# Attention scores in split float32r: hi/lo transposed Q and K tiles, row-paired score matmuls, re-budgeted exponent buffers

A Trainium2 kernel in Tile, reviewed for correctness before it was run.

## The reference

~~~python
import math
import jax, jax.numpy as jnp
from jax import lax
import numpy as np
D_MODEL = 1024
BATCH = 1
SEQ = 512
DEPTH = 2
N_MIXERS = 2
N_ATTN_LAYERS = (DEPTH + 1) // 2
N_GMLP_LAYERS = DEPTH // 2
D_FF = 2816
DIFF_HEADS = 8
DIFF_HEAD_DIM = D_MODEL // DIFF_HEADS // 2
DIFF_V_DIM = 2 * DIFF_HEAD_DIM
DIFF_QK_WIDTH = DIFF_HEADS * 2 * DIFF_HEAD_DIM
DIFF_V_WIDTH = DIFF_HEADS * DIFF_V_DIM
Q_BLOCK = 128
GMLP_HALF = 2 * D_MODEL
GMLP_GROUPS = 8
GMLP_CHUNK = 128
RMS_EPS = 1e-6
LN_EPS = 1e-5
kernel_name = "hybrid_diffattn_chunked_sgu_macaron"
def _rmsnorm(x, g):
    xf = x.astype(jnp.float32)
    y = xf * lax.rsqrt(jnp.mean(xf * xf, axis=-1, keepdims=True) + RMS_EPS)
    return (y * g.astype(jnp.float32)).astype(x.dtype)
def _layernorm(x, g, b):
    xf = x.astype(jnp.float32)
    mu = jnp.mean(xf, axis=-1, keepdims=True)
    xc = xf - mu
    var = jnp.mean(xc * xc, axis=-1, keepdims=True)
    y = xc * lax.rsqrt(var + LN_EPS) * g.astype(jnp.float32) + b.astype(jnp.float32)
    return y.astype(x.dtype)
def _swiglu_ffn(x, w_gate_up, w_down):
    g, u = jnp.split(x @ w_gate_up, 2, axis=-1)
    return (jax.nn.silu(g) * u) @ w_down
def _lambda_init(layer_idx):
    return 0.8 - 0.6 * math.exp(-0.3 * layer_idx)
def _diff_attention(h, w_in, w_out, q_norm, k_norm, lq1, lk1, lq2, lk2, subln, lam_init):
    B, S, _ = h.shape
    H, d, dv = DIFF_HEADS, DIFF_HEAD_DIM, DIFF_V_DIM
    q, k, v = jnp.split(h @ w_in, [DIFF_QK_WIDTH, 2 * DIFF_QK_WIDTH], axis=-1)
    q = _rmsnorm(q.reshape(B, S, H, 2, d), q_norm) * (d ** -0.5)
    k = _rmsnorm(k.reshape(B, S, H, 2, d), k_norm)
    v = v.reshape(B, S, H, dv)
    lam = (jnp.exp(jnp.sum(lq1.astype(jnp.float32) * lk1.astype(jnp.float32)))
           - jnp.exp(jnp.sum(lq2.astype(jnp.float32) * lk2.astype(jnp.float32)))
           + lam_init)
    outs = []
    for i in range(S // Q_BLOCK):
        L = (i + 1) * Q_BLOCK
        q_blk = q[:, i * Q_BLOCK:L]
        s = jnp.einsum('bqhcd,bkhcd->bhcqk', q_blk, k[:, :L]).astype(jnp.float32)
        qpos = i * Q_BLOCK + jnp.arange(Q_BLOCK)
        kpos = jnp.arange(L)
        mask = kpos[None, :] <= qpos[:, None]
        p = jax.nn.softmax(jnp.where(mask, s, -jnp.inf), axis=-1)
        a = (p[:, :, 0] - lam * p[:, :, 1]).astype(v.dtype)
        outs.append(jnp.einsum('bhqk,bkhe->bqhe', a, v[:, :L]))
    o = jnp.concatenate(outs, axis=1)
    o = _rmsnorm(o, subln) * (1.0 - lam_init)
    return o.reshape(B, S, DIFF_V_WIDTH) @ w_out
def _chunked_sgu(h, w_in, b_in, ln_g, ln_b, w_s, b_s, w_out, b_out):
    B, S, _ = h.shape
    z = jax.nn.gelu(h @ w_in + b_in, approximate=False)
    u, v = jnp.split(z, 2, axis=-1)
    v = _layernorm(v, ln_g, ln_b)
    nc = S // GMLP_CHUNK
    gc = GMLP_HALF // GMLP_GROUPS
    v = v.reshape(B, nc, GMLP_CHUNK, GMLP_GROUPS, gc)
    causal = jnp.tril(jnp.ones((GMLP_CHUNK, GMLP_CHUNK), dtype=bool))
    w = jnp.where(causal, w_s, 0.0)
    s = jnp.einsum('gts,bnsgc->bntgc', w, v) + jnp.transpose(b_s)[None, None, :, :, None]
    gated = u * s.reshape(B, S, GMLP_HALF)
    return gated @ w_out + b_out
def setup_inputs(seed: int = 0) -> dict:
    key = jax.random.key(seed)
    ks = jax.random.split(key, 32)
    f32 = jnp.float32
    nrm = lambda k, shape, scale: jax.random.normal(k, shape, f32) * scale
    gain = lambda k, shape: 1.0 + 0.02 * jax.random.normal(k, shape, f32)
    NA, NG = N_ATTN_LAYERS, N_GMLP_LAYERS
    return {
        "x": jax.random.normal(ks[0], (BATCH, SEQ, D_MODEL), f32),
        "ffn1_norm": gain(ks[1], (DEPTH, D_MODEL)),
        "ffn1_w_gate_up": nrm(ks[2], (DEPTH, D_MODEL, 2 * D_FF), D_MODEL ** -0.5),
        "ffn1_w_down": nrm(ks[3], (DEPTH, D_FF, D_MODEL), D_FF ** -0.5),
        "mix_norm": gain(ks[4], (DEPTH, D_MODEL)),
        "ffn2_norm": gain(ks[5], (DEPTH, D_MODEL)),
        "ffn2_w_gate_up": nrm(ks[6], (DEPTH, D_MODEL, 2 * D_FF), D_MODEL ** -0.5),
        "ffn2_w_down": nrm(ks[7], (DEPTH, D_FF, D_MODEL), D_FF ** -0.5),
        "attn_w_in": nrm(ks[8], (NA, D_MODEL, 2 * DIFF_QK_WIDTH + DIFF_V_WIDTH), D_MODEL ** -0.5),
        "attn_w_out": nrm(ks[9], (NA, DIFF_V_WIDTH, D_MODEL), DIFF_V_WIDTH ** -0.5),
        "attn_q_norm": gain(ks[10], (NA, DIFF_HEAD_DIM)),
        "attn_k_norm": gain(ks[11], (NA, DIFF_HEAD_DIM)),
        "attn_lambda_q1": nrm(ks[12], (NA, DIFF_HEAD_DIM), 0.1),
        "attn_lambda_k1": nrm(ks[13], (NA, DIFF_HEAD_DIM), 0.1),
        "attn_lambda_q2": nrm(ks[14], (NA, DIFF_HEAD_DIM), 0.1),
        "attn_lambda_k2": nrm(ks[15], (NA, DIFF_HEAD_DIM), 0.1),
        "attn_subln": gain(ks[16], (NA, DIFF_V_DIM)),
        "gmlp_w_in": nrm(ks[17], (NG, D_MODEL, 2 * GMLP_HALF), D_MODEL ** -0.5),
        "gmlp_b_in": nrm(ks[18], (NG, 2 * GMLP_HALF), 0.02),
        "gmlp_ln_g": gain(ks[19], (NG, GMLP_HALF)),
        "gmlp_ln_b": nrm(ks[20], (NG, GMLP_HALF), 0.02),
        "gmlp_w_s": nrm(ks[21], (NG, GMLP_GROUPS, GMLP_CHUNK, GMLP_CHUNK), 0.5 * GMLP_CHUNK ** -0.5),
        "gmlp_b_s": gain(ks[22], (NG, GMLP_GROUPS, GMLP_CHUNK)),
        "gmlp_w_out": nrm(ks[23], (NG, GMLP_HALF, D_MODEL), GMLP_HALF ** -0.5),
        "gmlp_b_out": nrm(ks[24], (NG, D_MODEL), 0.02),
    }
def reference(x, ffn1_norm, ffn1_w_gate_up, ffn1_w_down, mix_norm, ffn2_norm, ffn2_w_gate_up,
              ffn2_w_down, attn_w_in, attn_w_out, attn_q_norm, attn_k_norm, attn_lambda_q1,
              attn_lambda_k1, attn_lambda_q2, attn_lambda_k2, attn_subln, gmlp_w_in, gmlp_b_in,
              gmlp_ln_g, gmlp_ln_b, gmlp_w_s, gmlp_b_s, gmlp_w_out, gmlp_b_out):
    for i in range(DEPTH):
        x = x + 0.5 * _swiglu_ffn(_rmsnorm(x, ffn1_norm[i]), ffn1_w_gate_up[i], ffn1_w_down[i])
        h = _rmsnorm(x, mix_norm[i])
        j = i // N_MIXERS
        if i % N_MIXERS == 0:
            x = x + _diff_attention(h, attn_w_in[j], attn_w_out[j], attn_q_norm[j], attn_k_norm[j],
                                    attn_lambda_q1[j], attn_lambda_k1[j], attn_lambda_q2[j],
                                    attn_lambda_k2[j], attn_subln[j], _lambda_init(i))
        else:
            x = x + _chunked_sgu(h, gmlp_w_in[j], gmlp_b_in[j], gmlp_ln_g[j], gmlp_ln_b[j],
                                 gmlp_w_s[j], gmlp_b_s[j], gmlp_w_out[j], gmlp_b_out[j])
        x = x + 0.5 * _swiglu_ffn(_rmsnorm(x, ffn2_norm[i]), ffn2_w_gate_up[i], ffn2_w_down[i])
    return x
_first_inputs = setup_inputs
def setup_inputs(seed=0):
    import zlib
    import numpy as np
    out = dict(_first_inputs(seed))
    spreads = {}
    factors = {'ffn1_norm': 4.045,
     'ffn2_norm': 6.298,
     'attn_q_norm': 3.806,
     'attn_k_norm': 4.125,
     'attn_lambda_q2': 8.0,
     'attn_subln': 13.327,
     'gmlp_b_in': 5.564,
     'gmlp_ln_g': 64.0,
     'gmlp_ln_b': 64.0,
     'gmlp_b_s': 52.304,
     'gmlp_b_out': 34.592}
    for name, (base, spread) in spreads.items():
        noise = np.random.default_rng([zlib.crc32(name.encode()), seed]).standard_normal(out[name].shape)
        drawn = base * np.exp(spread * noise) if base else spread * noise
        out[name] = __import__('jax').numpy.asarray(drawn.astype(out[name].dtype))
    for name, factor in factors.items():
        out[name] = (out[name] * factor).astype(out[name].dtype)
    return out
_narrow_inputs = setup_inputs
def setup_inputs(seed=0):
    out = dict(_narrow_inputs(seed))
    wider = {'gmlp_ln_g': 8.78, 'gmlp_ln_b': 8.38, 'gmlp_b_s': 3.73, 'gmlp_b_out': 3.74}
    for name, times in wider.items():
        mean = out[name].mean()
        out[name] = (mean + times * (out[name] - mean)).astype(out[name].dtype)
    return out
_drawn_inputs = setup_inputs
def setup_inputs(seed=0):
    import zlib
    import numpy as np
    out = dict(_drawn_inputs(seed))
    spreads = {}
    factors = {}
    for name, (base, spread) in spreads.items():
        noise = np.random.default_rng([zlib.crc32(name.encode()), seed]).standard_normal(out[name].shape)
        drawn = base * np.exp(spread * noise) if base else spread * noise
        out[name] = __import__('jax').numpy.asarray(drawn.astype(out[name].dtype))
    for name, factor in factors.items():
        out[name] = (out[name] * factor).astype(out[name].dtype)
    return out
~~~

## The kernel before

This version passed the check below.

~~~python
import math
from contextlib import ExitStack
import concourse.bass as bass
import concourse.tile as tile
from concourse import mybir
from concourse.masks import make_identity
from concourse._compat import with_exitstack
F32 = mybir.dt.float32
F32R = mybir.dt.float32r
BF16 = mybir.dt.bfloat16
I32 = mybir.dt.int32
AF = mybir.ActivationFunctionType
ALU = mybir.AluOpType
AX = mybir.AxisListType
P = 128
S = 512
NT = S // P
D = 1024
KT = D // P
FF = 2816
FT = FF // P
FH = FT // 2
H = 8
HD = 64
G = 8
RMS_EPS = 1e-6
LN_EPS = 1e-5
LAM_INIT = 0.8 - 0.6 * math.exp(-0.3 * 0)
MASK = -1e30
RSQRT_MAGIC = float(0x5F3759DF)
C_GAIN = 0
C_BOUT = 48
C_SUBLN = 56
C_QN = 57
C_KN = 58
C_BU = 59
C_LAM = 75
N_SMALL = C_LAM + 4 * HD
DOWN_CUT = 6
O_BUFS = 4
U_BUFS = 4
QK_BUFS = 5
BANKS = {"pp": 4, "ps": 3, "po": 1}
HOP = 0.2
END = "end"
@with_exitstack
def kernel_body(
    ctx: ExitStack,
    tc: tile.TileContext,
    xT: bass.AP,
    small: bass.AP,
    gate_up: bass.AP,
    down: bass.AP,
    w_qk: bass.AP,
    w_v: bass.AP,
    w_ao: bass.AP,
    w_gv: bass.AP,
    w_gu: bass.AP,
    w_go: bass.AP,
    w_s: bass.AP,
    b_s: bass.AP,
    b_in: bass.AP,
    ln_g: bass.AP,
    ln_b: bass.AP,
    out: bass.AP,
):
    nc = tc.nc
    const = ctx.enter_context(tc.tile_pool(name="const", bufs=1))
    acts = ctx.enter_context(tc.tile_pool(name="acts", bufs=1))
    wraw = ctx.enter_context(tc.tile_pool(name="wraw", bufs=2))
    wsplit = ctx.enter_context(tc.tile_pool(name="wsplit", bufs=5))
    stat = ctx.enter_context(tc.tile_pool(name="stat", bufs=2))
    psum = ctx.enter_context(tc.tile_pool(name="psum", bufs=8, space=bass.MemoryType.PSUM))
    def bank(name, tag="ps"):
        return psum.tile([P, 512], F32, tag=tag, name=name, bufs=BANKS[tag])
    sm = const.tile([P, N_SMALL], F32, name="sm")
    x = [acts.tile([P, S], F32, name=f"x{k}") for k in range(KT)]
    xh = [acts.tile([P, S], F32R, name=f"xh{k}") for k in range(KT)]
    xl = [acts.tile([P, S], F32R, name=f"xl{k}") for k in range(KT)]
    ident = const.tile([P, P], F32, name="ident")
    make_identity(nc, ident)
    ident_b = const.tile([P, P], BF16, name="ident_b")
    make_identity(nc, ident_b)
    mask_b = const.tile([P, P], BF16, name="mask_b")
    nc.gpsimd.memset(mask_b, 0.0)
    nc.gpsimd.affine_select(
        out=mask_b, in_=mask_b, compare_op=ALU.is_ge, fill=MASK, base=0,
        pattern=[[-1, P]], channel_multiplier=1,
    )
    ones = const.tile([P, P], F32, name="ones")
    nc.vector.memset(ones, 1.0)
    ones_r = const.tile([P, P], F32R, name="ones_r")
    nc.scalar.activation(ones_r, ones, AF.Copy)
    def f32(ap):
        return ap.bitcast(F32)
    def load(src, n, name):
        raw = wraw.tile([P, 2048], F32, tag="raw", name=name)
        nc.sync.dma_start(raw[:, :n], src)
        return raw
    def split(raw, lo, n, name):
        wh = wsplit.tile([P, 1024], F32R, tag="wh", name=name + "h")
        wl = wsplit.tile([P, 1024], F32R, tag="wl", name=name + "l")
        nc.scalar.activation(wh[:, :n], raw[:, lo:lo + n], AF.Copy)
        nc.vector.tensor_tensor(wl[:, :n], raw[:, lo:lo + n], f32(wh[:, :n]), op=ALU.subtract)
        return wh, wl
    def mm3(ps, sh, sl, mh, ml, start, stop):
        nc.tensor.matmul(ps, sh, mh, start=start, stop=False)
        nc.tensor.matmul(ps, sh, ml, start=False, stop=False)
        nc.tensor.matmul(ps, sl, mh, start=False, stop=stop)
    def rsqrt(v, n, name):
        y = stat.tile([P, n], F32, tag=f"rs_y{n}", name=name + "y")
        t = stat.tile([P, n], F32, tag=f"rs_t{n}", name=name + "t")
        nc.vector.tensor_scalar(
            y.bitcast(I32), v.bitcast(I32), -0.5, RSQRT_MAGIC, op0=ALU.mult, op1=ALU.add
        )
        for _ in range(3):
            nc.vector.tensor_tensor(t, y, y, op=ALU.mult)
            nc.vector.scalar_tensor_tensor(t, t, -0.5, v, op0=ALU.mult, op1=ALU.mult)
            nc.vector.scalar_tensor_tensor(y, t, 1.5, y, op0=ALU.add, op1=ALU.mult)
        return y
    class Norm:
        def __init__(self, layer, kind, name):
            self.g0 = C_GAIN + (layer * 3 + kind) * KT
            self.name = name
            self.acc = stat.tile([P, S], F32, tag="sqacc", name=name + "acc", bufs=1)
        def add(self, k):
            self.halves(k)
            self.square(k)
        def halves(self, k):
            g = sm[:, self.g0 + k:self.g0 + k + 1]
            nc.scalar.activation(xh[k], x[k], AF.Copy, scale=g)
            nc.vector.scalar_tensor_tensor(xl[k], x[k], g, f32(xh[k]), op0=ALU.mult, op1=ALU.subtract)
        def square(self, k):
            if k == 0:
                nc.scalar.activation(self.acc, x[k], AF.Square)
            else:
                sq = stat.tile([P, S], F32, tag="sq", name=f"{self.name}sq{k}")
                nc.scalar.activation(sq, x[k], AF.Square)
                nc.vector.tensor_tensor(self.acc, self.acc, sq, op=ALU.add)
        def rstd(self):
            ps = bank(self.name + "ss", "po")
            for n in range(NT):
                nc.tensor.matmul(
                    ps[:, n:n + 1], self.acc[:, n * P:(n + 1) * P], ones[:, 0:1], start=True, stop=True
                )
            v = stat.tile([P, NT], F32, tag="rs_v4", name=self.name + "v")
            nc.vector.tensor_scalar(v, ps[:, :NT], 1.0 / D, RMS_EPS, op0=ALU.mult, op1=ALU.add)
            return rsqrt(v, NT, self.name)
        def rows(self, r):
            rh = stat.tile([P, NT], F32R, tag="rh", name=self.name + "rh")
            rl = stat.tile([P, NT], F32, tag="rl", name=self.name + "rl")
            nc.vector.tensor_scalar(rh, r, 1.0, None, op0=ALU.mult)
            nc.vector.tensor_tensor(rl, r, f32(rh), op=ALU.subtract)
            ps = bank(self.name + "rb", "po")
            for part, half in ((f32(rh), "h"), (rl, "l")):
                dg = stat.tile([P, NT, P], F32R, tag="sq", name=f"{self.name}dg{half}")
                nc.vector.tensor_tensor(
                    dg,
                    ident.unsqueeze(1).broadcast_to([P, NT, P]),
                    part.unsqueeze(2).broadcast_to([P, NT, P]),
                    op=ALU.mult,
                )
                nc.tensor.matmul(
                    ps, ones_r, dg.rearrange("p a b -> p (a b)"), start=(half == "h"), stop=(half == "l")
                )
            rb = stat.tile([P, S], F32, tag="rb", name=self.name + "rbs", bufs=1)
            nc.scalar.activation(rb, ps, AF.Copy)
            return rb
    def begin(norm):
        raw = wraw.tile([P, 2048], F32, tag="raw", name="w0")
        cuts = [(0, 1), (1, 2), (2, 4), (4, 6), (6, 8)]
        for a, b in cuts:
            for k in range(a, b):
                nc.sync.dma_start(x[k], xT[k])
            nc.sync.dma_start(raw[:, a * 256:b * 256], gate_up[0, 0][:, a * 256:b * 256])
        nc.sync.dma_start(sm[:, C_BOUT:], small[:, C_BOUT:])
        parts = [
            [wsplit.tile([P, 1024], F32R, tag=t, name=f"w0{q}{t}") for t in ("wh", "wl")] for q in range(2)
        ]
        for a, b in cuts:
            wh, wl = parts[a // 4]
            src, dst = raw[:, a * 256:b * 256], slice(a % 4 * 256, (a % 4 + b - a) * 256)
            norm.halves(a)
            nc.scalar.activation(wh[:, dst], src, AF.Copy)
            nc.vector.tensor_tensor(wl[:, dst], src, f32(wh[:, dst]), op=ALU.subtract)
            for k in range(a + 1, b):
                norm.halves(k)
        for k in range(KT):
            norm.square(k)
        return parts
    def ffn(layer, which, norm, nxt):
        f = layer * 2 + which
        nm = f"f{f}"
        with ExitStack() as c:
            hp = c.enter_context(tc.tile_pool(name=nm + "h", bufs=1, reuse_waits="tile"))
            tp = c.enter_context(tc.tile_pool(name=nm + "t", bufs=2, reuse_waits="tile"))
            def gated(j, jj, ps):
                gt = tp.tile([P, S], F32, tag="gt", name=f"{nm}g{j}")
                nc.vector.tensor_tensor(gt, ps[0], rb, op=ALU.mult)
                nc.scalar.activation(gt, gt, AF.Silu)
                ut = tp.tile([P, S], F32, tag="ut", name=f"{nm}u{j}")
                nc.vector.tensor_tensor(ut, ps[1], rb, op=ALU.mult)
                nc.vector.tensor_tensor(ut, ut, gt, op=ALU.mult)
                a = hp.tile([P, S], F32R, tag=f"hh{jj}", name=f"{nm}hh{j}")
                b = hp.tile([P, S], F32R, tag=f"hl{jj}", name=f"{nm}hl{j}")
                nc.scalar.activation(a, ut, AF.Copy)
                nc.vector.tensor_tensor(b, ut, f32(a), op=ALU.subtract)
                hh.append(a)
                hl.append(b)
            first = which == 0 and layer == 0
            rb = None
            for half in range(2):
                hh, hl, late = [], [], []
                for jj in range(FH):
                    j = half * FH + jj
                    if first and j == 0:
                        parts = begin(norm)
                    else:
                        raw = load(gate_up[f, j], 2 * D, f"{nm}gu{j}")
                        parts = [split(raw, q * D, D, f"{nm}w{j}{q}") for q in range(2)]
                    ps = [bank(f"{nm}p{j}{u}", "ps" if first and j == 1 else "pp") for u in range(2)]
                    for k in range(KT):
                        wh, wl = parts[k // 4]
                        for u in range(2):
                            c0 = slice((k % 4 * 2 + u) * P, (k % 4 * 2 + u + 1) * P)
                            mm3(ps[u], wh[:, c0], wl[:, c0], xh[k], xl[k], k == 0, k == KT - 1)
                        if rb is None and jj == first:
                            if k == 3:
                                r = norm.rstd()
                            elif k == KT - 1:
                                rb = norm.rows(r)
                    late.append((j, jj, ps))
                    if rb is not None:
                        for unit in late:
                            gated(*unit)
                        late = []
                for m in range(KT):
                    raw = load(down[f, half, m], FH * P, f"{nm}d{half}{m}")
                    parts = [
                        split(raw, 0, DOWN_CUT * P, f"{nm}dw{half}{m}a"),
                        split(raw, DOWN_CUT * P, (FH - DOWN_CUT) * P, f"{nm}dw{half}{m}b"),
                    ]
                    pt = bank(f"{nm}dp{half}{m}", "pp")
                    for k in range(FH):
                        wh, wl = parts[k // DOWN_CUT]
                        c0 = slice((k % DOWN_CUT) * P, (k % DOWN_CUT + 1) * P)
                        mm3(pt, wh[:, c0], wl[:, c0], hh[k], hl[k], k == 0, k == FH - 1)
                    nc.vector.scalar_tensor_tensor(x[m], pt, 0.5, x[m], op0=ALU.mult, op1=ALU.add)
                    if half == 1:
                        if nxt is not None:
                            nxt.add(m)
                        else:
                            nc.sync.dma_start(out[m], x[m])
    class Weights:
        def __init__(self, srcs):
            self.srcs, self.raws, self.parts, self.ready = srcs, {}, {}, {}
        def fetch(self, i):
            if i < len(self.srcs) and i not in self.raws:
                self.raws[i] = load(self.srcs[i][1], 2048, f"{self.srcs[i][0]}r")
        def use(self, p):
            for q in range(p, p + 3):
                if q < 2 * len(self.srcs) and q not in self.parts:
                    self.fetch(q // 2)
                    self.parts[q] = split(self.raws[q // 2], q % 2 * 1024, 1024, f"{self.srcs[q // 2][0]}s{q % 2}")
                    self.ready[q] = yield 0, [("A", 0.95), ("D", 1.14)], False
            self.fetch((p + 2) // 2 + 1)
            yield 0, [], self.ready[p]
    def interleave(tasks):
        done, state, sent, now = {}, {}, {}, 0.0
        clock = {"A": 0.0, "D": 0.0}
        todo = list(tasks)
        while todo:
            best, first = None, None
            for task in todo:
                name, after, gen = task
                if any(d.lstrip("<") not in done for d in after):
                    continue
                at = max([state.get(name, 0.0)] + [done[d] for d in after if d[0] != "<"])
                if at <= now:
                    best = task
                    break
                if first is None or at < first:
                    first = at
            if best is None:
                now = first
                continue
            name, after, gen = best
            try:
                products, chain, wait = gen.send(sent.get(name))
            except StopIteration:
                done[name] = max(now, state.get(name, 0.0))
                todo.remove(best)
                continue
            now += products
            t = now
            for e, d in chain:
                t = max(t + HOP, clock[e]) + d
                clock[e] = t
            sent[name] = t
            if wait == END:
                done[name] = t + HOP
                todo.remove(best)
            else:
                state[name] = t + HOP if wait is True else max(now, wait or 0.0)
    def project(weights, p, nm, norm, rr, taken):
        ps = [bank(f"{nm}p{n}", "pp") for n in range(NT)]
        def products(k, n):
            wh, wl = weights.parts[p + k // 2]
            c0, t0 = slice(k % 2 * 512, (k % 2 + 1) * 512), slice(n * P, (n + 1) * P)
            mm3(ps[n], xh[k][:, t0], xl[k][:, t0], wh[:, c0], wl[:, c0], k == 0, k == KT - 1)
        for k in range(KT - 2):
            if k % 2 == 0:
                yield from weights.use(p + k // 2)
            for n in range(NT):
                products(k, n)
                if n % 2 == 1:
                    yield 1.3, [], False
        if not rr:
            rr["r"] = norm.rstd()
        yield from weights.use(p + 3)
        for n in range(NT):
            products(KT - 2, n)
            products(KT - 1, n)
            yield 1.3, taken(n, ps[n]), False
    def attention(norm, nxt):
        with ExitStack() as c:
            a2 = c.enter_context(tc.tile_pool(name="a2", bufs=2, reuse_waits="tile"))
            kg = const.tile([P, 1], F32, name="kg")
            nc.vector.tensor_scalar(
                kg, sm[:, C_KN:C_KN + 1], sm[:, C_QN:C_QN + 1], HD ** -0.5, op0=ALU.mult, op1=ALU.mult
            )
            sg = const.tile([P, 1], F32, name="sg")
            nc.vector.tensor_scalar(sg, sm[:, C_SUBLN:C_SUBLN + 1], 1.0 - LAM_INIT, None, op0=ALU.mult)
            lq = sm[:, C_LAM:C_LAM + 4 * HD].rearrange("p (a b d) -> p a b d", a=2, b=2)
            lp = const.tile([P, 2, HD], F32, name="lp")
            nc.vector.tensor_tensor(lp, lq[:, :, 0, :], lq[:, :, 1, :], op=ALU.mult)
            ls = const.tile([P, 2], F32, name="ls")
            nc.vector.reduce_sum(ls, lp, axis=AX.X)
            nc.scalar.activation(ls, ls, AF.Exp)
            nlam = const.tile([P, 1], F32, name="nlam")
            nc.vector.tensor_tensor(nlam, ls[:, 1:2], ls[:, 0:1], op=ALU.subtract)
            nc.vector.tensor_scalar(nlam, nlam, -LAM_INIT, None, op0=ALU.add)
            order = [("qk", 0), ("v", 0), ("qk", 1), ("qk", 2), ("qk", 3), ("v", 1)] + [("w", hp) for hp in range(4)]
            srcs, where = [], {}
            for w, i in order:
                where[w, i] = 2 * len(srcs)
                if w == "w":
                    srcs.append((f"aw{i}", w_ao[i]))
                else:
                    srcs += [(f"a{w}{i}{t}", (w_qk if w == "qk" else w_v)[i, t]) for t in range(2)]
            weights = Weights(srcs)
            rr = {}
            qks, ssqs, kts, rqs, vts, ocs, sms, es, ats, ons, outs = {}, {}, {}, {}, {}, {}, {}, {}, {}, {}, {}
            def qk_block(hp):
                nm = f"qk{hp}"
                ssqs[hp] = stat.tile([P, NT, 8], F32, tag="ssq", name=nm + "ssq")
                def taken(n, ps):
                    sq = stat.tile([P, S], F32, tag="sq", name=f"{nm}sq{n}")
                    nc.scalar.activation(sq, ps, AF.Square)
                    qks[hp, n] = a2.tile([P, 512], F32, tag="qk", name=f"{nm}n{n}", bufs=QK_BUFS)
                    nc.scalar.activation(qks[hp, n], ps, AF.Copy)
                    nc.vector.reduce_sum(ssqs[hp][:, n, :], sq.rearrange("p (g d) -> p g d", d=HD), axis=AX.X)
                    return [("A", 1.0), ("D", 0.6)]
                yield from project(weights, where["qk", hp], nm, norm, rr, taken)
            def v_block(b):
                vts[b] = a2.tile([P, NT, 512], F32, tag="vt", name=f"vt{b}", bufs=2)
                def taken(n, ps):
                    nc.scalar.activation(vts[b][:, n, :], ps, AF.Copy, scale=rr["r"][:, n:n + 1])
                    return [("A", 0.6)]
                yield from project(weights, where["v", b], f"v{b}", norm, rr, taken)
            def qk_norm(hp):
                nm = f"qk{hp}"
                if "r2" not in rr:
                    r2 = rr["r2"] = const.tile([P, NT], F32, name="r2")
                    nc.vector.tensor_tensor(r2, rr["r"], rr["r"], op=ALU.mult)
                    nc.vector.tensor_scalar(r2, r2, 1.0 / HD, None, op0=ALU.mult)
                rs = stat.tile([P, NT, 8], F32, tag="rsv", name=nm + "rsv")
                nc.vector.tensor_tensor(
                    rs, ssqs[hp], rr["r2"].unsqueeze(2).broadcast_to([P, NT, 8]), op=ALU.mult
                )
                rsf = rs.rearrange("p a b -> p (a b)")
                nc.vector.tensor_scalar(rsf, rsf, RMS_EPS, None, op0=ALU.add)
                y = rsqrt(rsf, NT * 8, nm)
                rq = rqs[hp] = a2.tile([P, NT, 8], F32, tag="rq", name=nm + "rq", bufs=3)
                nc.vector.tensor_tensor(
                    rq, y.rearrange("p (a b) -> p a b", b=8),
                    rr["r"].unsqueeze(2).broadcast_to([P, NT, 8]), op=ALU.mult,
                )
                yield 0, [("D", 2.8)], True
                for n in range(NT):
                    kk = qks[hp, n][:, 256:512].rearrange("p (g d) -> p g d", d=HD)
                    nc.vector.tensor_tensor(
                        kk, kk, rq[:, n, 4:8].unsqueeze(2).broadcast_to([P, 4, HD]), op=ALU.mult
                    )
                yield 0, [("D", 1.3)], END
            def qk_turn(hp):
                nm = f"qk{hp}"
                kts[hp] = {}
                for j in (0, 2, 1, 3):
                    pt = bank(f"{nm}t{j}")
                    for n in range(NT):
                        nc.tensor.transpose(pt[:, n * P:(n + 1) * P], qks[hp, n][:, j * P:(j + 1) * P], ident)
                    st = a2.tile([P, S], F32, tag=f"qkT{j}", name=f"{nm}T{j}", bufs=2)
                    if j < 2:
                        nc.scalar.activation(st, pt, AF.Copy)
                    else:
                        nc.scalar.activation(st, pt, AF.Copy, scale=kg)
                    kts[hp][j] = st
                    yield 0.44, [("A", 0.57)], END if j == 3 else False
            def scores(h, i):
                hp, hh, nm = h // 2, h % 2, f"a{h}"
                qT, kT, rq = kts[hp][hh], kts[hp][2 + hh], rqs[hp]
                if i == 0:
                    sms[h] = stat.tile([P, 2, NT], F32, tag="sums", name=nm + "sums", bufs=4)
                sums = sms[h]
                L = (i + 1) * P
                ee = []
                for cc in range(2):
                    c0 = slice(cc * HD, (cc + 1) * HD)
                    ps = bank(f"{nm}s{i}{cc}")
                    nc.tensor.matmul(ps[:, :L], qT[c0, i * P:L], kT[c0, :L], start=True, stop=False)
                    nc.tensor.matmul(ps[:, i * P:L], ident_b, mask_b, start=False, stop=True)
                    mx = stat.tile([P, 2], F32, tag="mx", name=f"{nm}m{i}{cc}", bufs=8)
                    nc.vector.reduce_max(mx[:, 0:1], ps[:, :L], axis=AX.X)
                    sc = rq[:, i, hh * 2 + cc:hh * 2 + cc + 1]
                    nc.vector.tensor_scalar(mx[:, 1:2], mx[:, 0:1], sc, -1.0, op0=ALU.mult, op1=ALU.mult)
                    e = a2.tile([P, L], F32, tag=f"e{cc}{i}", name=f"{nm}e{i}{cc}", bufs=2 - cc)
                    nc.scalar.activation(
                        e, ps[:, :L], AF.Exp, bias=mx[:, 1:2], scale=sc, accum_out=sums[:, cc, i:i + 1]
                    )
                    ee.append(e)
                cf = stat.tile([P, 1], F32, tag="cf", name=f"{nm}cf{i}", bufs=8)
                nc.vector.reciprocal(cf, sums[:, 1, i:i + 1])
                nc.vector.tensor_scalar(cf, cf, sums[:, 0, i:i + 1], nlam, op0=ALU.mult, op1=ALU.mult)
                nc.vector.scalar_tensor_tensor(ee[0], ee[1], cf, ee[0], op0=ALU.mult, op1=ALU.add)
                es[h, i] = ee[0]
                yield (
                    0.44 * (i + 1) + 0.12,
                    [("D", 0.7 + 0.27 * i), ("A", 0.86 + 0.22 * i), ("D", 0.4), ("D", 0.25 + 0.13 * i)], END,
                )
            def turn(h, i):
                nm, L = f"a{h}", (i + 1) * P
                e = es.pop((h, i))
                pt = bank(f"{nm}at{i}")
                for j in range(i + 1):
                    nc.tensor.transpose(pt[:, j * P:(j + 1) * P], e[:, j * P:(j + 1) * P], ident)
                at = a2.tile([P, L], F32, tag=f"at{i}", name=f"{nm}atT{i}", bufs=1)
                nc.scalar.activation(at, pt[:, :L], AF.Copy)
                ats[h, i] = at
                yield 0.11 * (i + 1), [("A", 0.25 + 0.09 * i)], END
            def values(h, i):
                at = ats.pop((h, i))
                if i == 0:
                    ocs[h] = bank(f"a{h}o", "po")
                for j in range(i + 1):
                    nc.tensor.matmul(
                        ocs[h][:, i * P:(i + 1) * P], at[:, j * P:(j + 1) * P],
                        vts[h // 4][:, j, h % 4 * P:(h % 4 + 1) * P],
                        start=(j == 0), stop=(j == i),
                    )
                yield 0.22 * (i + 1), [], END
            def head_norm(h):
                nm, sums = f"a{h}", sms.pop(h)
                oc = a2.tile([P, S], F32, tag="on", name=nm + "on", bufs=2)
                nc.scalar.activation(oc, ocs.pop(h), AF.Copy)
                sq = stat.tile([P, S], F32, tag="sq", name=nm + "sq")
                nc.scalar.activation(sq, oc, AF.Square)
                ss = stat.tile([P, NT], F32, tag="oss", name=nm + "ss")
                nc.vector.reduce_sum(ss, sq.rearrange("p (n e) -> p n e", e=P), axis=AX.X)
                yield 0, [("A", 1.0), ("D", 0.6)], True
                r0 = stat.tile([P, NT], F32, tag="or0", name=nm + "r0")
                nc.vector.reciprocal(r0, sums[:, 0, :])
                v = stat.tile([P, NT], F32, tag="ov", name=nm + "v")
                nc.vector.tensor_tensor(v, ss, r0, op=ALU.mult)
                nc.vector.tensor_tensor(v, v, r0, op=ALU.mult)
                nc.vector.tensor_scalar(v, v, 1.0 / P, RMS_EPS, op0=ALU.mult, op1=ALU.add)
                y = rsqrt(v, NT, nm)
                nc.vector.tensor_tensor(y, y, r0, op=ALU.mult)
                on = oc.rearrange("p (n e) -> p n e", e=P)
                nc.vector.tensor_tensor(on, on, y.unsqueeze(2).broadcast_to([P, NT, P]), op=ALU.mult)
                ons[h] = on
                yield 0, [("D", 3.4)], END
            def head_turn(h):
                nm, on = f"a{h}", ons.pop(h)
                pt = bank(nm + "ot")
                for n in range(NT):
                    nc.tensor.transpose(pt[:, n * P:(n + 1) * P], on[:, n, :], ident)
                oh = a2.tile([P, S], F32R, tag="oh", name=nm + "oh", bufs=O_BUFS)
                ol = a2.tile([P, S], F32R, tag="ol", name=nm + "ol", bufs=O_BUFS)
                nc.scalar.activation(oh, pt, AF.Copy, scale=sg)
                nc.vector.scalar_tensor_tensor(ol, pt, sg, f32(oh), op0=ALU.mult, op1=ALU.subtract)
                outs[h] = (oh, ol)
                yield 0.44, [("A", 0.57), ("D", 0.66)], END
            def out_part(hp):
                last = order[-1] == ("w", hp)
                for m in range(KT):
                    p = where["w", hp] + m // 4
                    if m % 4 == 0:
                        yield from weights.use(p)
                    wh, wl = weights.parts[p]
                    pt = bank(f"aop{hp}{m}", "pp")
                    for k in range(2):
                        c0 = slice((m % 4 * 2 + k) * P, (m % 4 * 2 + k + 1) * P)
                        oh, ol = outs[hp * 2 + k]
                        mm3(pt, wh[:, c0], wl[:, c0], oh, ol, k == 0, k == 1)
                    nc.vector.tensor_tensor(x[m], pt, x[m], op=ALU.add)
                    if last:
                        nxt.add(m)
                        yield 1.3, [("D", 0.6), ("A", 1.1), ("D", 1.3)], False
                    else:
                        yield 1.3, [("D", 0.6)], False
            tasks = []
            for hp in range(4):
                after = [f"z{hp}"] + ([f"<s{h}.3" for h in (2 * hp - 4, 2 * hp - 3)] if hp >= 2 else [])
                tasks.append((f"t{hp}", after, qk_turn(hp)))
                tasks.append((f"z{hp}", [f"qk{hp}"], qk_norm(hp)))
                for h in (2 * hp, 2 * hp + 1):
                    for i in range(NT):
                        q = h * NT + i
                        at = lambda d: [f"{(q - d) // NT}.{(q - d) % NT}"] if q >= d else []
                        tasks.append((f"p{h}.{i}", [f"e{h}.{i}", f"v{h // 4}"] + [f"<p{t}" for t in at(1)]
                                      + ([f"<n{h - 1}"] if h >= 1 else []), values(h, i)))
                        tasks.append((f"e{h}.{i}", [f"s{h}.{i}"] + [f"<p{t}" for t in at(NT)]
                                      + [f"<e{t}" for t in at(1)], turn(h, i)))
                        tasks.append((f"s{h}.{i}", [f"t{hp}"] + [f"<e{t}" for t in at(2 * NT)]
                                      + [f"<s{t}" for t in at(1)], scores(h, i)))
                    tasks.append((f"n{h}", [f"p{h}.3"], head_norm(h)))
                    tasks.append((f"o{h}", [f"n{h}"] + ([f"w{(h - O_BUFS) // 2}"] if h >= O_BUFS else []),
                                  head_turn(h)))
            prev = []
            for w, i in order:
                if w == "w":
                    tasks.append((f"w{i}", [f"o{2 * i}", f"o{2 * i + 1}"] + prev, out_part(i)))
                else:
                    tasks.append((f"{w}{i}", prev, qk_block(i) if w == "qk" else v_block(i)))
                prev = [f"{w}{i}"]
            interleave(tasks)
    def gmlp(norm, nxt):
        with ExitStack() as c:
            ap = c.enter_context(tc.tile_pool(name="gp", bufs=1, reuse_waits="tile"))
            a2 = c.enter_context(tc.tile_pool(name="g2", bufs=2, reuse_waits="tile"))
            wT = ap.tile([P, G, P], F32, name="wT")
            nc.sync.dma_start(wT, w_s)
            nc.gpsimd.affine_select(
                out=wT, in_=wT, compare_op=ALU.is_ge, fill=0.0, base=0,
                pattern=[[0, G], [1, P]], channel_multiplier=-1,
            )
            bs = ap.tile([P, G, P], F32, name="bs")
            nc.sync.dma_start(bs, b_s.unsqueeze(0).broadcast_to([P, G, P]))
            v32 = [ap.tile([P, 2 * D], F32, name=f"gv{n}") for n in range(NT)]
            st = ap.tile([P, NT, 4, 6], F32, name="lnst")
            mv = ap.tile([P, NT, 2], F32, name="lnmv")
            order = [("v", b) for b in range(4)] + [("u", c) for c in range(8)]
            order += [("w", 0)] + [("u", c) for c in range(8, 12)] + [("w", 1)]
            order += [("u", c) for c in range(12, 16)] + [("w", 2), ("w", 3)]
            srcs, where, pieces = [], {}, 0
            for w, b in order:
                where[w, b] = pieces
                if w == "u":
                    pieces += 1
                    if b % 2 == 0:
                        srcs.append((f"gu{b}", w_gu[b // 2]))
                else:
                    pieces += 4
                    srcs += [(f"g{w}{b}{t}", (w_gv if w == "v" else w_go)[b, t]) for t in range(2)]
            weights = Weights(srcs)
            rr, us, gts = {}, {}, {}
            def row(src, b, tag):
                t = a2.tile([P, 512], F32, tag=tag, name=f"{tag}{b}", bufs=1)
                nc.sync.dma_start(t, src[:, b * 512:(b + 1) * 512].broadcast_to([P, 512]))
                return t
            def v_block(b):
                br = row(b_in, 4 + b, "bin")
                def taken(n, ps):
                    z = v32[n][:, b * 512:(b + 1) * 512]
                    nc.vector.scalar_tensor_tensor(z, ps, rr["r"][:, n:n + 1], br, op0=ALU.mult, op1=ALU.add)
                    nc.scalar.activation(z, z, AF.Gelu)
                    nc.vector.bn_stats(st[:, n, b, :], z)
                    return [("D", 0.66), ("A", 0.5), ("D", 0.6)]
                yield from project(weights, where["v", b], f"gv{b}", norm, rr, taken)
            def u_tile(c):
                if "rb" not in rr:
                    rr["rb"] = norm.rows(rr["r"])
                yield from weights.use(where["u", c])
                wh, wl = weights.parts[where["u", c]]
                ps = bank(f"gup{c}", "pp")
                for k in range(KT):
                    c0 = slice(k * P, (k + 1) * P)
                    mm3(ps, wh[:, c0], wl[:, c0], xh[k], xl[k], k == 0, k == KT - 1)
                    if k % 2 == 1 and k < KT - 1:
                        yield 1.3, [], False
                ut = us[c] = a2.tile([P, S], F32, tag="gut", name=f"gut{c}", bufs=U_BUFS)
                nc.vector.tensor_tensor(ut, ps, rr["rb"], op=ALU.mult)
                nc.scalar.activation(ut, ut, AF.Gelu, bias=sm[:, C_BU + c:C_BU + c + 1])
                yield 1.3, [("D", 0.6), ("A", 0.6)], END
            def layer_norm():
                for n in range(NT):
                    nc.vector.bn_aggr(mv[:, n, :], st[:, n].rearrange("p a b -> p (a b)"))
                v = stat.tile([P, NT], F32, tag="rs_v4", name="lnv")
                nc.vector.tensor_scalar(v, mv[:, :, 1], LN_EPS, None, op0=ALU.add)
                rr["y"] = rsqrt(v, NT, "ln")
                yield 0, [("D", 4.0)], END
            def affine(b):
                gr, lr = row(ln_g, b, "lng"), row(ln_b, b, "lnb")
                for n in range(NT):
                    vv = v32[n][:, b * 512:(b + 1) * 512]
                    nc.vector.scalar_tensor_tensor(vv, vv, mv[:, n, 0:1], gr, op0=ALU.subtract, op1=ALU.mult)
                    nc.vector.scalar_tensor_tensor(vv, vv, rr["y"][:, n:n + 1], lr, op0=ALU.mult, op1=ALU.add)
                    yield 0, [("D", 1.3)], END if n == NT - 1 else True
            def mix(c):
                b, j, g = c // 4, c % 4, c // 2
                if j == 0:
                    gts[b] = (
                        a2.tile([P, 4, S], F32R, tag="gh", name=f"gh{b}"),
                        a2.tile([P, 4, S], F32R, tag="gl", name=f"gl{b}"),
                    )
                gh, gl = (t[:, j, :] for t in gts[b])
                ps = bank(f"gs{c}")
                for n in range(NT):
                    nc.tensor.matmul(
                        ps[:, n * P:(n + 1) * P], v32[n][:, c * P:(c + 1) * P], wT[:, g, :], start=True, stop=True
                    )
                ut = us.pop(c)
                t = a2.tile([P, S], F32, tag="gst", name=f"gst{c}", bufs=1)
                nc.vector.tensor_tensor(
                    t.rearrange("p (n t) -> p n t", t=P), ps.rearrange("p (n t) -> p n t", t=P),
                    bs[:, g, :].unsqueeze(1).broadcast_to([P, NT, P]), op=ALU.add,
                )
                nc.vector.tensor_tensor(ut, ut, t, op=ALU.mult)
                nc.scalar.activation(gh, ut, AF.Copy)
                nc.vector.tensor_tensor(gl, ut, f32(gh), op=ALU.subtract)
                yield 0.87, [("D", 1.2), ("A", 0.5), ("D", 0.6)], END
            def out_part(b):
                gh, gl = gts[b]
                for m in range(KT):
                    p = where["w", b] + m // 2
                    if m % 2 == 0:
                        yield from weights.use(p)
                    wh, wl = weights.parts[p]
                    pt = bank(f"gop{b}{m}", "pp")
                    for k in range(4):
                        c0 = slice((m % 2 * 4 + k) * P, (m % 2 * 4 + k + 1) * P)
                        mm3(pt, wh[:, c0], wl[:, c0], gh[:, k, :], gl[:, k, :], k == 0, k == 3)
                    if b == 0:
                        nc.vector.scalar_tensor_tensor(
                            x[m], pt, sm[:, C_BOUT + m:C_BOUT + m + 1], x[m], op0=ALU.add, op1=ALU.add
                        )
                    else:
                        nc.vector.tensor_tensor(x[m], pt, x[m], op=ALU.add)
                    if b == 3:
                        nxt.add(m)
                        yield 2.6, [("D", 0.6), ("A", 1.1), ("D", 1.3)], False
                    else:
                        yield 2.6, [("D", 0.6)], False
            tasks = []
            for c in range(16):
                b = c // 4
                tasks.append((f"m{c}", [f"u{c}", f"f{b}"] + ([f"w{b - 2}"] if b >= 2 else []), mix(c)))
                if c % 4 == 3:
                    tasks.append((f"f{b}", ["ln"] + ([f"<m{4 * b - 1}"] if b else []), affine(b)))
            tasks.append(("ln", ["v3"], layer_norm()))
            prev = []
            for w, b in order:
                after = [f"m{c}" for c in range(4 * b, 4 * b + 4)] if w == "w" else []
                if w == "u" and b >= U_BUFS:
                    after = [f"<m{b - U_BUFS}"]
                tasks.append((f"{w}{b}", prev + after, {"v": v_block, "u": u_tile, "w": out_part}[w](b)))
                prev = [f"<{w}{b}"]
            interleave(tasks)
    nc.sync.dma_start(sm[:, :C_BOUT], small[:, :C_BOUT])
    n0 = Norm(0, 0, "n0")
    n1 = Norm(0, 1, "n1")
    ffn(0, 0, n0, n1)
    n2 = Norm(0, 2, "n2")
    attention(n1, n2)
    n3 = Norm(1, 0, "n3")
    ffn(0, 1, n2, n3)
    n4 = Norm(1, 1, "n4")
    ffn(1, 0, n3, n4)
    n5 = Norm(1, 2, "n5")
    gmlp(n4, n5)
    ffn(1, 1, n5, None)
def _layout(i):
    import numpy as np
    f = {k: np.asarray(v) for k, v in i.items()}
    a = {}
    a["xT"] = f["x"][0].T.reshape(KT, P, S)
    gains = np.stack([f["ffn1_norm"], f["mix_norm"], f["ffn2_norm"]], 1)
    cols = [gains.reshape(6 * KT, P).T, f["gmlp_b_out"][0].reshape(KT, P).T, f["attn_subln"][0][:, None]]
    for n in ("attn_q_norm", "attn_k_norm"):
        cols.append(np.concatenate([f[n][0], f[n][0]])[:, None])
    cols.append(f["gmlp_b_in"][0, :2 * D].reshape(16, P).T)
    lam = np.concatenate([f["attn_lambda_" + n][0] for n in ("q1", "k1", "q2", "k2")])
    cols.append(np.broadcast_to(lam, (P, 4 * HD)))
    a["small"] = np.concatenate(cols, 1)
    gu = np.stack([f["ffn1_w_gate_up"], f["ffn2_w_gate_up"]], 1).reshape(4, KT, P, 2, FT, P)
    a["gate_up"] = gu.transpose(0, 4, 2, 1, 3, 5).reshape(4, FT, P, 2 * D)
    dn = np.stack([f["ffn1_w_down"], f["ffn2_w_down"]], 1).reshape(4, 2, FH, P, KT, P)
    a["down"] = dn.transpose(0, 1, 4, 3, 2, 5).reshape(4, 2, KT, P, FH * P)
    def moving(w):
        k, n = w.shape
        w = w.reshape(2, 4, P, n // 512, 512)
        return w.transpose(3, 0, 2, 1, 4).reshape(n // 512, 2, P, 2048)
    w = f["attn_w_in"][0]
    qk = np.stack([w[:, :D].reshape(D, 4, 256), w[:, D:2 * D].reshape(D, 4, 256)], 2)
    a["w_qk"] = moving(qk.reshape(D, 2 * D))
    a["w_v"] = moving(w[:, 2 * D:])
    wo = f["attn_w_out"][0].reshape(4, 2, P, KT, P)
    a["w_ao"] = wo.transpose(0, 2, 3, 1, 4).reshape(4, P, 2048)
    w = f["gmlp_w_in"][0]
    a["w_gv"] = moving(w[:, 2 * D:])
    a["w_gu"] = w[:, :2 * D].reshape(KT, P, 4, 2, 2, P).transpose(2, 3, 1, 4, 0, 5).reshape(8, P, 2048)
    wg = f["gmlp_w_out"][0].reshape(4, 4, P, 2, 4, P)
    a["w_go"] = wg.transpose(0, 3, 2, 4, 1, 5).reshape(4, 2, P, 2048)
    a["w_s"] = f["gmlp_w_s"][0].transpose(2, 0, 1)
    a["b_s"] = f["gmlp_b_s"][0]
    a["b_in"] = f["gmlp_b_in"]
    a["ln_g"] = f["gmlp_ln_g"]
    a["ln_b"] = f["gmlp_ln_b"]
    return {k: np.ascontiguousarray(v) for k, v in a.items()}
_INS = [
    "xT", "small", "gate_up", "down", "w_qk", "w_v", "w_ao", "w_gv", "w_gu", "w_go", "w_s", "b_s",
    "b_in", "ln_g", "ln_b",
]
def kernel(**inputs):
    import numpy as np
    import concourse.bacc as _bacc
    import concourse.tile as _tile
    from concourse import mybir as _mybir
    from concourse.bass_utils import run_bass_kernel_spmd as _run
    laid = _layout(inputs)
    nc = _bacc.Bacc("TRN2", target_bir_lowering=False, num_devices=1)
    arrays, args = {}, []
    for name in _INS:
        a = laid[name]
        arrays[f"in_{name}_dram"] = a
        args.append(nc.dram_tensor(f"in_{name}_dram", a.shape, _mybir.dt.from_np(a.dtype), kind="ExternalInput").ap())
    args.append(nc.dram_tensor("out_dram", (KT, P, S), F32, kind="ExternalOutput").ap())
    with _tile.TileContext(nc) as tc:
        kernel_body(tc, *args)
    r = _run(nc, [arrays], core_ids=[0])
    got = r.results[0]["out_dram"]
    return np.ascontiguousarray(got.reshape(D, S).T)[None]
~~~

## The change

The attention scores move from plain fp32 matmuls to the three-product float32r scheme used elsewhere in the kernel. Each transposed Q and K tile is split into a high and a low float32r half, and each score is hi·hi + hi·lo + lo·hi. The two 64-row components of a head are issued alternately into separate PSUM banks, so that their row groups of the PE array can overlap. The extra SBUF is paid for by rotating three slots per Q/K half and by sharing one exponent tag for the second component.

~~~diff
--- before.py
+++ after.py
@@ -399,33 +399,46 @@
                 for j in (0, 2, 1, 3):
                     pt = bank(f"{nm}t{j}")
                     for n in range(NT):
                         nc.tensor.transpose(pt[:, n * P:(n + 1) * P], qks[hp, n][:, j * P:(j + 1) * P], ident)
-                    st = a2.tile([P, S], F32, tag=f"qkT{j}", name=f"{nm}T{j}", bufs=2)
+                    th = a2.tile([P, S], F32R, tag="qk"[j // 2] + "Th", name=f"{nm}Th{j}", bufs=3)
+                    tl = a2.tile([P, S], F32R, tag="qk"[j // 2] + "Tl", name=f"{nm}Tl{j}", bufs=3)
                     if j < 2:
-                        nc.scalar.activation(st, pt, AF.Copy)
+                        nc.scalar.activation(th, pt, AF.Copy)
+                        nc.vector.tensor_tensor(tl, pt, f32(th), op=ALU.subtract)
                     else:
-                        nc.scalar.activation(st, pt, AF.Copy, scale=kg)
-                    kts[hp][j] = st
-                    yield 0.44, [("A", 0.57)], END if j == 3 else False
+                        nc.scalar.activation(th, pt, AF.Copy, scale=kg)
+                        nc.vector.scalar_tensor_tensor(tl, pt, kg, f32(th), op0=ALU.mult, op1=ALU.subtract)
+                    kts[hp][j] = (th, tl)
+                    yield 0.44, [("A", 0.57), ("D", 0.69)], END if j == 3 else False
             def scores(h, i):
                 hp, hh, nm = h // 2, h % 2, f"a{h}"
                 qT, kT, rq = kts[hp][hh], kts[hp][2 + hh], rqs[hp]
                 if i == 0:
                     sms[h] = stat.tile([P, 2, NT], F32, tag="sums", name=nm + "sums", bufs=4)
                 sums = sms[h]
                 L = (i + 1) * P
                 ee = []
+                pss = [bank(f"{nm}s{i}{cc}") for cc in range(2)]
+                rows = [slice(cc * HD, (cc + 1) * HD) for cc in range(2)]
+                for a, b in ((0, 0), (0, 1), (1, 0)):
+                    for cc in range(2):
+                        c0 = rows[cc]
+                        nc.tensor.matmul(
+                            pss[cc][:, :L], qT[a][c0, i * P:L], kT[b][c0, :L], start=(a + b == 0), stop=False
+                        )
                 for cc in range(2):
-                    c0 = slice(cc * HD, (cc + 1) * HD)
-                    ps = bank(f"{nm}s{i}{cc}")
-                    nc.tensor.matmul(ps[:, :L], qT[c0, i * P:L], kT[c0, :L], start=True, stop=False)
-                    nc.tensor.matmul(ps[:, i * P:L], ident_b, mask_b, start=False, stop=True)
+                    nc.tensor.matmul(pss[cc][:, i * P:L], ident_b, mask_b, start=False, stop=True)
+                for cc in range(2):
+                    ps = pss[cc]
                     mx = stat.tile([P, 2], F32, tag="mx", name=f"{nm}m{i}{cc}", bufs=8)
                     nc.vector.reduce_max(mx[:, 0:1], ps[:, :L], axis=AX.X)
                     sc = rq[:, i, hh * 2 + cc:hh * 2 + cc + 1]
                     nc.vector.tensor_scalar(mx[:, 1:2], mx[:, 0:1], sc, -1.0, op0=ALU.mult, op1=ALU.mult)
-                    e = a2.tile([P, L], F32, tag=f"e{cc}{i}", name=f"{nm}e{i}{cc}", bufs=2 - cc)
+                    if cc == 0:
+                        e = a2.tile([P, L], F32, tag=f"e{i}", name=f"{nm}e{i}{cc}", bufs=2)
+                    else:
+                        e = a2.tile([P, S], F32, tag="e", name=f"{nm}e{i}{cc}", bufs=2)[:, :L]
                     nc.scalar.activation(
                         e, ps[:, :L], AF.Exp, bias=mx[:, 1:2], scale=sc, accum_out=sums[:, cc, i:i + 1]
                     )
                     ee.append(e)
@@ -434,9 +447,9 @@
                 nc.vector.tensor_scalar(cf, cf, sums[:, 0, i:i + 1], nlam, op0=ALU.mult, op1=ALU.mult)
                 nc.vector.scalar_tensor_tensor(ee[0], ee[1], cf, ee[0], op0=ALU.mult, op1=ALU.add)
                 es[h, i] = ee[0]
                 yield (
-                    0.44 * (i + 1) + 0.12,
+                    0.17 * (i + 1) + 0.16,
                     [("D", 0.7 + 0.27 * i), ("A", 0.86 + 0.22 * i), ("D", 0.4), ("D", 0.25 + 0.13 * i)], END,
                 )
             def turn(h, i):
                 nm, L = f"a{h}", (i + 1) * P
~~~

## The check

The check is the build for the chip, then a run in the instruction-level simulator with its race detector on. The run must end, and the outputs must be finite and agree with the reference within bounds. The ways it can end:

A. it passes
B. a data race: two accesses to the same memory (SBUF, PSUM or DRAM) that nothing orders, a PSUM bank conflict among them
C. a semaphore race: a wait that different increments can meet, or an increment or clear that is not ordered with a wait and can change what the wait sees
D. deadlock or hang: instructions wait on each other for ever, whether the build finds the cycle, the simulator stops, or the run times out
E. NaN or inf turns up in an output or on the way
F. wrong values: finite, but they differ from the reference by more than the check allows
G. a read of memory that was never written or still holds another tile's data, or an access out of bounds
H. the build refuses the kernel: no space, an operand or instruction that the hardware rules do not allow, or a check of the builder such as low-precision accumulation
I. the chip stops the program with an error

## The review, before the run

**SBUF space, the tightest count.** With 32-byte padding per partition:
- `const` is 4064 bytes, `acts` 49152, `wraw` 16384, `wsplit` 40960 and `stat` 10368, together 120928.
- The new `a2` holds `qk` 10240, `vt` 16384, `rq` 384, four T tags × 3 × 2048 = 24576, `e{i}` 10240, `e` 4096, `at` 5120, `on` 4096 and `oh`/`ol` 16384. That is 91520.
- The total is 212448. The Trainium skill's SBUF page leaves about 208 KiB (212992) after the descriptor scratch, so 544 bytes remain.
- The gmlp phase already built at about 211456. Without folding the `e1{i}` tags into `e`, attention would need 213472 and would not fit.

It fits unless hidden overhead exceeds 544 bytes.

**Slots of the transposed tiles, second in risk.** Each hi/lo tag now has three slots and takes one tile per head, so head h reuses head h-3. The guard is still `[f"<s{h}.3" for h in (2 * hp - 4, 2 * hp - 3)]`. It covers heads 4 and 6, but not 3 over 0, 5 over 2, or 7 over 4. If `t1` were emitted before `s0.3`, two stuck `pt` banks would leave the scores one of the three `ps` banks.

Tracing `interleave` closes this:
- `s0.*` and `s1.*` need only `t0` and the previous score, so they are emitted in one burst during `v0`. `t1` waits for `z1`, hence for all of `qk1`, a projection of about 21 µs.
- `s2.*` needs `t1` and `e0.*`, which are emitted before `qk1` ends. The burst follows `t1`, while `t2` waits for `qk2` and `z2`.
- `s4.*` needs `t2` and `e2.*`. `e2.3` needs only `s2.3`, `p1.3` and the earlier `e`. `t3` waits for `qk3` and `z3`.
- Earlier head pairs also precede `t{hp}` in the task list.

The modelled D backlog delays `z{hp}` as well, so the margin stays at many microseconds. Every reused slot has its last reader emitted earlier, although no stated dependency guarantees it.

**Other rings under the changed costs.** `sums`, `at`, `e{i}`, `oh` and `po` are held by explicit `<e`, `<p`, `<n` and `w` edges. `qk` (five slots) needs `t{hp}` before the next block's evacuations, which fall at the end of that block. `on` needs `o4` before `n6`. The serial `n4`, `n5` chains put `n6` after `w0`. The shared `e` tile is written and consumed inside one `scores` call.

**PSUM.** `pss` takes two distinct banks of three. The paired row groups write different banks, so the row-tile restriction in the Trainium skill's PSUM page is met. Within each bank, `start=(a + b == 0)` is set once over `:L`. The later products and the mask accumulate, and the mask alone carries `stop=True`. DVE's `tl` reads `f32(th)`, so it follows ACT's read of the same `pt` bank.

**Operands.** `tensor_tensor(tl, pt, f32(th))` has one PSUM input. The `kg` form matches the existing `oh`/`ol` code. Both matmul operands are float32r tiles written as float32r. K=64 at partition 64 was already used in fp32. M is 128. Float32r with K=64 and N=128 is new, but nothing shown forbids it.

**Indices.** `"qk"[j // 2]` gives q for j 0 and 1, k for j 2 and 3. `kts[hp][2 + hh]` returns the right pair. `[:, :L]` on the shared tile is fully written before it is read.

**Numerics.** Only lo·lo is dropped, as in `mm3`. Scores have a spread near 16, and Q and K already carry the same split error from the projection, so the added error is of the same order. Mask, maximum and `sc` are unchanged.

Least trusted: the three-slot rotation against its old two-head guard, then the 544 spare bytes.

Chances: A 0.81, B 0.02, C 0.01, D 0.06, E 0.01, F 0.02, G 0.01, H 0.05, I 0.01.

Forecast: A

## The result

The version passed the check. It also gave the right result on a Trainium2 chip.

## An earlier try

An earlier version of this change failed with a data race:

~~~text
PsumBankConflict: PSUM bank conflict (core 0): PE WRITE(a0s00_2839) and the earlier PE WRITE(a0s00_2839) both use PSUM bank 4, partitions 0-31, and nothing orders them: the earlier instruction is PE instruction #1768 and engine PE is only synchronized with PE instructions through #1738. PSUM collision: two Tensor Engine matmuls from different row tiles (stationary operands at SBUF partitions 0 and 64, tiling mode 64x128) write the same PSUM bank quadrant (partitions 0-127 and 0-127) without ordering. The PE array runs different row tiles of one tiling mode concurrently; on trn2 this is NRT error 1004 (PSUM_COLLISION) at 4 or more fp32 columns per matmul and silently wrong sums at 1-2 columns. Order the two with a semaphore wait, or put them on different banks. (neuron-cc's scheduler fences such pairs, in a pass concourse does not run; Tile serializes the accesses to each PSUM bank.)
[cut]
~~~

From that version to this one:

~~~diff
--- before.py
+++ after.py
@@ -426,12 +426,8 @@
                         nc.tensor.matmul(
                             pss[cc][:, :L], qT[a][c0, i * P:L], kT[b][c0, :L], start=(a + b == 0), stop=False
                         )
-                for half in range(2):
-                    for cc in range(2):
-                        c0 = rows[cc ^ half]
-                        nc.tensor.matmul(
-                            pss[cc][:, i * P:L], ident_b[c0, :], mask_b[c0, :], start=False, stop=(half == 1)
-                        )
+                for cc in range(2):
+                    nc.tensor.matmul(pss[cc][:, i * P:L], ident_b, mask_b, start=False, stop=True)
                 for cc in range(2):
                     ps = pss[cc]
                     mx = stat.tile([P, 2], F32, tag="mx", name=f"{nm}m{i}{cc}", bufs=8)
~~~

## Which parts matter

Each of these was run through the same check:

- the change without its part at lines 403 to 409 (from `st = a2.tile([P, S], F32, tag=f"qkT{j}", name=f"{nm}T{j}", bufs=2)`) of the kernel before: was refused by the build ("IndexError: too many indices for AP: access pattern is 1-dimensional, but 2 were indexed /   line 685, in kernel_body: attention(n1, n2) /   line 547, in attention: interleave(tasks)")
- the change without its part at lines 427 to 427 (from `e = a2.tile([P, L], F32, tag=f"e{cc}{i}", name=f"{nm}e{i}{cc}", bufs=2`) of the kernel before: was refused by the build ("ValueError: Not enough space for pool "a2" with 90.375 kb per partition, max_allocated=0 in MemoryType.SB. There was 89.75 kb per partition left /   Pool allocated at kernel.py:327 /   line 750, in kernel: kernel_body(tc, *args)")

## Why

**The row tiles and the banks.** The earlier try decides this point. It differs from this version only in the mask matmuls. There `ident_b[c0, :]` and `mask_b[c0, :]` were sliced with `c0 = rows[cc ^ half]`, so each score bank received one mask half from each row group.

Take head 0, `i` 0, component 0, the tile named `a0s00`. Its three products and its first mask half come from partitions 0-63. Its second mask half comes from partitions 64-127. The tool reported two PE writes of that tile "from different row tiles (stationary operands at SBUF partitions 0 and 64, tiling mode 64x128)" with nothing ordering them. The only matmul of that tile at partition 64 is the second mask half, so it must be one of the pair. Which row-0 matmul was the other is not counted here.

In this version no score tile gets matmuls from two row tiles of that mode; a bank meets the other row group only when its slot passes to a later tile, which waits for the earlier tile's release. The products of component `cc` use only `rows[cc]` and write only `pss[cc]`. Neighbouring matmuls in the paired loop therefore differ in row group and in bank together. The mask is `ident_b, mask_b` at full height, 128 rows, so it is not one of two 64-row tiles. The kernel before already put a full-height mask into a bank after a 64-row product, and it passed. What mechanism separates the two heights is not shown.

**One accumulation group per bank.** `start=(a + b == 0)` is true only for hi·hi, the first matmul into each bank. The lo products and the mask then add. Writing `start=(a == 0)` would also set it for hi·lo, and by the Trainium skill's PSUM page that write replaces the hi·hi sum instead of adding to it. Not run.

**SBUF space.** The `a2` tags add up to 91520 bytes, 89.375 KiB. The run without the shared `e` tag was refused: it asked for 90.375 kb where 89.75 kb was left. The 1 KiB between 90.375 and 89.375 is exactly what folding the `e1{i}` tags (5120 bytes) into `e` (2 × 2048) saves. This version thus fits with 0.375 KiB, 384 bytes, to spare. A fourth slot on the four T tags would cost 8192 bytes and could not fit.

**Three slots per Q/K half.** Each tag takes one tile per head, so head h takes the slot of head h-3. The guard `[f"<s{h}.3" for h in (2 * hp - 4, 2 * hp - 3)]` covers 4 over 1 and 6 over 3. It does not name 3 over 0, 5 over 2 or 7 over 4.

In those cases the emission order protects. `t1` waits for `z1` and so for all of `qk1`, sixteen steps of 1.3, or 20.8 in the model's units. The scores of head 0 need only `t0` and the score before them. A similar pattern holds for `t2` and `t3`, except that the scores of heads 2 and 4 also need `e` turns of two heads before. The order is computed in Python from fixed numbers, so it does not vary from run to run.

Had `t1` come before `s0.3`, the slip would have been a slot wait. The writer of head 3's tiles stands first in code and would hold `ps` banks. The scores of head 0, later in code, would hold the slots and still need `ps` banks. Not run; the pass shows only that the present numbers avoid it.

**Numerics.** Of the four products only lo·lo is dropped, as in `mm3`. The check and the chip both accept the result.

**Not settled.** The run without the split tiles stopped with an IndexError because `qT[a]` then indexes a single tile. It shows that the two parts belong together and nothing about precision. How much error is left, how far the emission order could shift, and whether the row groups really overlap are not shown.

## On a chip

The chip result reported here was right, so the main gap is closed for this version. The tool message of the earlier try gives error 1004 for a row-tile collision at 4 or more fp32 columns per matmul and silently wrong sums at 1-2. The score and mask matmuls here write at least 128 columns, so the race detector and the right chip result both support the bank layout. How many chip runs were made, and whether the paired matmuls overlapped in time, is not shown.

## The review in hindsight

The forecast was right. The step that decided it was tracing `interleave` past the stated edges: "`t1` waits for `z1`, hence for all of `qk1`", which closed the slot reuse that the old guard no longer names. The space count also held: the refused run confirms that the pool does not fit with the exponent tags unfolded.

Two real flaws remain. "544 bytes remain" is too generous: the refused run reports 89.75 kb left, so 384 bytes remain, and the other pools or the limit were off by 160 bytes.

The PSUM paragraph says "The paired row groups write different banks" and then, of the mask, only that it accumulates and carries `stop=True`. It never works out which rows the mask matmuls use, although they write both banks right after the row-tile products. That was the place where the earlier try failed. The unsliced operands `ident_b, mask_b` show in one look that the mask is no 64-row tile. It deserved a place in the list of least trusted spots.

## What to carry to other kernels

When matmuls are paired on different row groups, list for each PSUM bank every matmul that writes it, with its start partition and height, bias and mask matmuls included. Two row tiles of one tiling mode that write one bank and quadrant with nothing ordering them are a conflict even within a single accumulation group, and the earlier try was flagged although Tile built it. When a change splits buffers in two, add up the pool in bytes against the space left, and look again at every reuse guard that was written for the old slot count.
